# A change to a kernel

A Trainium2 kernel in Tile. Each change is traced through the code before it is run; then its result is given, and at the end why.

## The inputs

From the reference program:

~~~python
D_MODEL = 2048
BATCH = 1
SEQ = 256
DEPTH = 1
D_CONV = D_MODEL // 2
CONV_WIDTH = 3
N_HEADS = 16
N_KV_HEADS = 4
HEAD_DIM = 64
D_ATTN = N_HEADS * HEAD_DIM
D_KV = N_KV_HEADS * HEAD_DIM
WINDOW = 128
BLOCK = 128
ROPE_THETA = 10000.0
N_BRANCH = 2
D_FF = 5632
EPS = 1e-6
SPLIT_SIZES = (D_CONV, D_CONV, D_CONV, D_ATTN, D_KV, D_KV, D_MODEL, D_MODEL)
SPLIT_POINTS = tuple(int(p) for p in np.cumsum(SPLIT_SIZES)[:-1])
D_IN_PROJ = int(sum(SPLIT_SIZES))
kernel_name = "hybrid_gated_shortconv_swa_convffn"
_drawn_inputs = setup_inputs
def setup_inputs(seed: int = 0) -> dict:
    key = jax.random.key(seed)
    ks = jax.random.split(key, 16)
    f32 = jnp.float32
    def nrm(k, shape, fan_in):
        return jax.random.normal(k, shape, f32) * (fan_in ** -0.5)
    x = jax.random.normal(ks[0], (BATCH, SEQ, D_MODEL), f32)
    return {
        "x": x,
        "norm_mix_g": 1.0 + 0.02 * jax.random.normal(ks[1], (DEPTH, D_MODEL), f32),
        "w_in": nrm(ks[2], (DEPTH, D_MODEL, D_IN_PROJ), D_MODEL),
        "b_gate": 0.02 * jax.random.normal(ks[3], (DEPTH, N_BRANCH * D_MODEL), f32),
        "conv_a_w": nrm(ks[4], (DEPTH, CONV_WIDTH, D_CONV), CONV_WIDTH),
        "w_out_a": nrm(ks[5], (DEPTH, D_CONV, D_MODEL), D_CONV),
        "sink_logits": 0.5 * jax.random.normal(ks[6], (DEPTH, N_HEADS), f32),
        "w_o_attn": nrm(ks[7], (DEPTH, D_ATTN, D_MODEL), D_ATTN),
        "w_mix_out": nrm(ks[8], (DEPTH, D_MODEL, D_MODEL), D_MODEL),
        "norm_ffn_g": 1.0 + 0.02 * jax.random.normal(ks[9], (DEPTH, D_MODEL), f32),
        "ffn_w_up": nrm(ks[10], (DEPTH, D_MODEL, 2 * D_FF), D_MODEL),
        "ffn_conv_w": nrm(ks[11], (DEPTH, CONV_WIDTH, 2 * D_FF), CONV_WIDTH),
        "ffn_conv_b": 0.02 * jax.random.normal(ks[12], (DEPTH, 2 * D_FF), f32),
        "ffn_w_down": nrm(ks[13], (DEPTH, D_FF, D_MODEL), D_FF),
        "norm_final_g": 1.0 + 0.02 * jax.random.normal(ks[14], (D_MODEL,), f32),
    }
def setup_inputs(seed=0):
    import zlib
    import numpy as np
    out = dict(_drawn_inputs(seed))
    spreads = {}
    factors = {'norm_mix_g': 2.88,
     'b_gate': 8.0,
     'sink_logits': 64.0,
     'norm_ffn_g': 12.908,
     'ffn_conv_b': 13.439,
     'norm_final_g': 7.759}
    for name, (base, spread) in spreads.items():
        noise = np.random.default_rng([zlib.crc32(name.encode()), seed]).standard_normal(out[name].shape)
        drawn = base * np.exp(spread * noise) if base else spread * noise
        out[name] = __import__('jax').numpy.asarray(drawn.astype(out[name].dtype))
    for name, factor in factors.items():
        out[name] = (out[name] * factor).astype(out[name].dtype)
    return out
~~~

## The kernel

This version passes the check below.

~~~python
from contextlib import ExitStack
import concourse.bass as bass
import concourse.tile as tile
from concourse import mybir
from concourse._compat import with_exitstack
F32 = mybir.dt.float32
F32R = mybir.dt.float32r
AF = mybir.ActivationFunctionType
ALU = mybir.AluOpType
AX = mybir.AxisListType
PSUM = bass.MemoryType.PSUM
P = 128
D = 2048
T = 256
KT = D // P
D_CONV = 1024
HEADS = 16
HD = 64
D_FF = 5632
FT = D_FF // P
EPS = 1e-6
WINDOW = 128
THETA = 10000.0
CH = 8
QUAD = 4
WIDE = 6
V_GFFN = 0
V_GFIN = V_GFFN + KT
V_BGATE = V_GFIN + KT
V_CONVA = V_BGATE + 2 * KT
V_FCW = V_CONVA + 3 * 8
V_FCB = V_FCW + 3 * 2 * FT
V_SINK = V_FCB + 2 * FT
V_END = V_SINK + HEADS
C_COS = 0
C_SIN = C_COS + T
C_MASK = C_SIN + T
C_ID = C_MASK + T
C_END = C_ID + P
PAIRS = [(t, 4 + t) for t in range(4)] + [(8 + t, 12 + t) for t in range(4)]
@with_exitstack
def hybrid_block_kernel(
    ctx: ExitStack, tc: tile.TileContext, head, wide, xT, w_in, w_gate, w_oa, w_o, w_mix, w_up, w_dn, w_end, vec, cst, out
):
    nc = tc.nc
    ctx.enter_context(tc.manual_schedule())
    cpool = ctx.enter_context(tc.tile_pool(name="cpool", bufs=1))
    wpool = ctx.enter_context(tc.tile_pool(name="wpool", bufs=4))
    spool = ctx.enter_context(tc.tile_pool(name="spool", bufs=2))
    lin = ctx.enter_context(tc.tile_pool(name="lin", bufs=3, space=PSUM))
    aps = ctx.enter_context(tc.tile_pool(name="aps", bufs=1, space=PSUM))
    x = cpool.tile([P, KT, T], F32, tag="x", name="x")
    vt = cpool.tile([P, V_END], F32, tag="vt", name="vt")
    ones = cpool.tile([P, P], F32, tag="ones", name="ones")
    eps = cpool.tile([P, 1], F32, tag="eps", name="eps")
    nsink = cpool.tile([P, HEADS], F32, tag="nsink", name="nsink")
    def col(i):
        return vt[:, i : i + 1]
    def by_half(a):
        return a.rearrange("p (s h t) -> p h s t", s=2, h=2)
    box = {}
    def lazy(key, make):
        if key not in box:
            box[key] = make()
        return box[key]
    due, active = [], []
    now, count = [0], [0]
    def at(n, fn):
        due.append((n, count[0], fn))
        count[0] += 1
    def later(n, fn):
        at(now[0] + n, fn)
    def begin(fn, *args):
        g = fn(*args)
        if hasattr(g, "send") and next(g, 0) != 0:
            active.append(g)
    def step():
        for g in list(active):
            if next(g, 0) == 0:
                active.remove(g)
    def finish():
        while active:
            step()
    def run_due():
        step()
        while True:
            ready = sorted(d for d in due if d[0] <= now[0])
            if not ready:
                return
            due.remove(ready[0])
            begin(ready[0][2])
    FETCH, HI, LO = 6, 3, 2
    TURNS, BEHIND = (1, 5, 9, 15), {"s": (1, 5), "ptp": (1, 5), "av": (1, 4)}
    pairs = [0]
    order = {"due": None, "turned": set()}
    def turns(which=TURNS):
        order["due"], order["turned"] = which, set()
    bank_tags = {}
    taken = [0]
    def quad_banks():
        q = taken[0] % 3
        taken[0] += 1
        where = [(aps, "s0"), (aps, "s1")], [(aps, "tp2"), (aps, "av")], [(lin, "ps"), (lin, "ps")]
        return [pool.tile([P, QUAD * P], F32, tag=tag, name="pq") for pool, tag in where[q]]
    def run(groups):
        chunks = []
        for size, jobs, wide in groups:
            n = jobs[0][1]
            if wide:
                for k in range(n):
                    chunks.append((None, [(job, k) for job in jobs], wide))
                continue
            for k0 in range(0, n, size):
                k1 = min(n, k0 + size)
                for job in jobs:
                    w = job[0][:, k0:k1].rearrange("p k (q f) -> p (k q) f", f=P)
                    chunks.append((w, [(job, k) for k in range(k0, k1)], None))
        raws, his, los, banks = {}, {}, {}, {}
        was_quad = [False]
        def size(c):
            w, blocks, _ = chunks[c]
            return len(blocks) if w is None else w.shape[1]
        def pieces(c):
            n = size(c)
            return ((0, 2), (2, n)) if c < 3 else ((0, n),)
        def fetch(c):
            w, blocks, pre = chunks[c]
            if pre is not None:
                raws[c] = pre(0, c)
            else:
                raw = wpool.tile([P, CH, P], F32, tag="raw", name="raw", bufs=5)
                nc.sync.dma_start(raw[:, : w.shape[1], :], w)
                raws[c] = lambda a, b, raw=raw: raw[:, a:b, :]
        def high(c):
            _, blocks, pre = chunks[c]
            if pre is not None:
                pre(1, c)
            (_, _, _, _, *kind), k0 = blocks[0]
            if kind == ["halves"]:
                last = lazy("last", lambda: cpool.tile([P, FT, P], F32R, tag="B", name="last"))
                his[c] = last[:, k0 : k0 + len(blocks), :]
            else:
                his[c] = wpool.tile([P, CH, P], F32R, tag="whi", name="whi")
            for a, b in pieces(c):
                nc.scalar.copy(his[c][:, a:b, :], raws[c](a, b))
            if pre is not None:
                pre(2, c)
        def low(c):
            _, blocks, pre = chunks[c]
            if pre is not None:
                pre(3, c)
            los[c] = wpool.tile([P, CH, P], F32R, tag="wlo", name="wlo", bufs=3)
            raw = raws.pop(c)
            for a, b in pieces(c):
                nc.vector.tensor_tensor(los[c][:, a:b, :], raw(a, b), his[c][:, a:b, :], op=ALU.subtract)
        nxt = 0
        for c, (_, blocks, _) in enumerate(chunks):
            while nxt <= c + FETCH:
                for fn, i in ((fetch, nxt), (high, nxt - FETCH + HI), (low, nxt - FETCH + LO)):
                    if 0 <= i < len(chunks):
                        fn(i)
                nxt += 1
            hi, lo = his.pop(c), los.pop(c)
            ended = []
            for i, (job, k) in enumerate(blocks):
                _, n, rhs, epi, *kind = job
                if kind == ["quad"]:
                    if k == 0:
                        banks[id(job)] = quad_banks()
                        was_quad[0] = True
                    a, last = rhs(k), k == n - 1
                    wh, wl = (
                        w[:, QUAD * i : QUAD * i + QUAD, :].rearrange("p q f -> p (q f)") for w in (hi, lo)
                    )
                    for h, ps in enumerate(banks[id(job)]):
                        ah, al = (a[:, o + h * P : o + h * P + P] for o in (0, T))
                        nc.tensor.matmul(ps, ah, wh, start=k == 0, stop=False)
                        nc.tensor.matmul(ps, al, wh, start=False, stop=False)
                        nc.tensor.matmul(ps, ah, wl, start=False, stop=last)
                    if last:
                        ended.append(job)
                    continue
                if was_quad[0]:
                    was_quad[0] = False
                    turns()
                if k == 0:
                    tag = bank_tags.get(id(job))
                    pool = aps if tag else lin
                    banks[id(job)] = pool.tile([P, 2 * T], F32, tag=tag or "ps", name="ps")
                ps = banks[id(job)]
                a, last, half = rhs(k), k == n - 1, bool(kind and k)
                if order["due"] and n >= KT:
                    order["turned"] = {pairs[0] + d for d in order["due"]}
                    order["due"] = None
                turned = half or pairs[0] in order["turned"]
                assert half or not turned or k
                pairs[0] += 1
                both = by_half(ps)[:, 0] if half else ps
                moving = by_half(a)[:, 0] if half else a
                products = [
                    lambda: nc.tensor.matmul(both, hi[:, i, :], moving, start=k == 0, stop=last and turned),
                    lambda: nc.tensor.matmul(
                        ps[:, 0:T], lo[:, i, :], a[:, 0:T], start=False, stop=last and not turned
                    ),
                ]
                for product in reversed(products) if turned else products:
                    product()
                if last:
                    ended.append(job)
            now[0] += 1
            run_due()
            for job in ended:
                begin(job[3], banks.pop(id(job)))
        finish()
    def split(dst, src):
        nc.scalar.copy(dst[:, 0:T], src)
        yield 1
        nc.vector.tensor_tensor(dst[:, T : 2 * T], src, dst[:, 0:T], op=ALU.subtract)
    def gsplit_hi(dst, src, g):
        nc.scalar.mul(dst[:, 0:T], src, g)
    def gsplit_lo(dst, src, g):
        nc.vector.scalar_tensor_tensor(dst[:, T : 2 * T], src, g, dst[:, 0:T], op0=ALU.mult, op1=ALU.subtract)
    def total(ps, dst=None):
        b = ev.tile([P, T], F32, tag="evb", name="evb")
        nc.scalar.copy(b, ps[:, T : 2 * T])
        yield 1
        if dst is None:
            dst = ev.tile([P, T], F32, tag="evt", name="evt")
        nc.vector.tensor_tensor(dst, ps[:, 0:T], b, op=ALU.add)
        return dst
    S = 32
    def by_block_of_tokens(a):
        return a.rearrange("p (h a i) -> p h a i", h=2, a=4)
    under_way = [0]
    def quad(*epis, stage, bufs):
        def go(banks):
            while under_way[0] >= bufs:
                yield 1
            under_way[0] += 1
            pool = stage()
            d = pool.tile([P, 4, 2, QUAD * S], F32, tag="qd", name="qd", bufs=bufs)
            for h, ps in enumerate(banks):
                nc.vector.transpose(d[:, :, h, :], ps)
                yield 1
            f = pool.tile([P, 4, 2, QUAD, S], F32, tag="qf", name="qf", bufs=bufs)
            for a in range(4):
                for b in range(4):
                    nc.sync.dma_start(
                        f[S * b : S * b + S, a].rearrange("p h m i -> p (h m i)"),
                        d[S * a : S * a + S, b].rearrange("p h x -> p (h x)"),
                    )
            for _ in range(2):
                yield 1
            for m, epi in enumerate(epis):
                begin(epi, f[:, :, :, m, :].rearrange("p a h i -> p h a i"))
                yield 1
            under_way[0] -= 1
        return go
    rr = {}
    def inv_rms(parts, r, pool, tag="tp"):
        n = r.shape[-1]
        acc = aps.tile([P, 2 * T], F32, tag=tag, name="nps")[:, 0:n]
        for i, a in enumerate(parts):
            nc.tensor.matmul(acc, ones, a, start=i == 0, stop=i == len(parts) - 1)
        yield 1
        r0 = spool.tile([P, T], F32, tag="sq", name="r0")[:, 0:n]
        nc.scalar.activation(r0, acc, AF.Ln, bias=eps)
        v = pool.tile([P, T], F32, tag="evt", name="nv")[:, 0:n]
        nc.vector.tensor_scalar(v, acc, EPS, None, op0=ALU.add)
        nc.scalar.activation(r0, r0, AF.Exp, scale=-0.5)
        yield 1
        t = spool.tile([P, T], F32, tag="evs", name="nt", bufs=3)[:, 0:n]
        nc.vector.tensor_tensor(t, r0, r0, op=ALU.mult)
        nc.vector.scalar_tensor_tensor(t, t, -0.5, v, op0=ALU.mult, op1=ALU.mult)
        nc.vector.scalar_tensor_tensor(r, t, 1.5, r0, op0=ALU.add, op1=ALU.mult)
    def new_r(name):
        rr["r"] = cpool.tile([P, T], F32, tag="r", name=name)
        return rr["r"]
    def conv3(dst, src, w0, w1, w2, bias):
        if bias is None:
            nc.scalar.mul(dst, src, w1)
        else:
            nc.scalar.activation(dst, src, AF.Identity, bias=bias, scale=w1)
        yield 1
        nc.vector.scalar_tensor_tensor(dst[:, 1:T], src[:, 0 : T - 1], w0, dst[:, 1:T], op0=ALU.mult, op1=ALU.add)
        nc.vector.scalar_tensor_tensor(
            dst[:, 0 : T - 1], src[:, 1:T], w2, dst[:, 0 : T - 1], op0=ALU.mult, op1=ALU.add
        )
    def sumsq(k, src, acc):
        sq = spool.tile([P, T], F32, tag="sq", name="sq") if k else acc
        nc.gpsimd.tensor_tensor(sq, src, src, op=ALU.mult)
        if k:
            nc.gpsimd.tensor_tensor(acc, acc, sq, op=ALU.add)
    p0 = ctx.enter_context(ExitStack())
    p1 = p0.enter_context(tc.tile_pool(name="p1", bufs=1))
    ev = p0.enter_context(tc.tile_pool(name="ev", bufs=2))
    HEAD = KT + 4 * P
    hd = p1.tile([P, HEAD], F32, tag="hd", name="hd")
    ct = p1.tile([P, C_END], F32, tag="ct", name="ct")
    ident = ct[:, C_ID : C_ID + P]
    hb = p1.tile([P, WIDE, P], F32, tag="hb", name="hb")
    wm = p1.tile([P, 2 * T], F32R, tag="wm", name="wm")
    nc.vector.memset(wm.bitcast(F32), 1.0)
    nc.vector.memset(ones, 1.0 / D)
    nc.vector.memset(eps, EPS)
    xs = cpool.tile([P, KT, 2 * T], F32R, tag="A", name="xs")
    warm = aps.tile([P, 2 * T], F32, tag="tp", name="warm")
    for _ in range(11):
        nc.tensor.matmul(warm, wm[:, 0:P], wm, start=True, stop=True)
    sq1 = cpool.tile([P, KT, T], F32, tag="B", name="sq1")
    xk = {}
    def by_block(a):
        return a.rearrange("p (b t) -> p b t", t=P)
    def pre_x(stage, k):
        if stage == 0:
            if k == 0:
                nc.sync.dma_start(hd, head[:, :HEAD])
                nc.scalar.dma_start(hb, by_block(head[:, HEAD:]))
                first = by_block(hd[:, KT:])
                xk[0], xk[1] = first[:, 0:2, :], hb[:, 4:6, :]
                return lambda a, b: first[:, 2 + a : 2 + b, :] if b <= 2 else hb[:, a - 2 : b - 2, :]
            raw = wpool.tile([P, CH, P], F32, tag="raw", name="raw", bufs=5)
            x0 = 2 if k == 1 else 0
            nc.sync.dma_start(raw[:, x0:, :], wide[k, :, x0:, :])
            if k > 1:
                xk[k] = raw[:, 0:2, :]
            if k == KT - 1:
                nc.sync.dma_start(ct, cst)
                nc.sync.dma_start(vt, vec)
            return lambda a, b: raw[:, 2 + a : 2 + b, :]
        g, hi, lo = hd[:, k : k + 1], by_block(xs[:, k, 0:T]), by_block(xs[:, k, T : 2 * T])
        if stage == 1:
            if k >= 3:
                nc.scalar.mul(hi, xk[k], g)
        elif stage == 2:
            for i in (k - 1, k)[0 if k else 1 : 2 if k == KT - 1 else 1]:
                nc.scalar.square(by_block(sq1[:, i, :]), xk[i])
        else:
            if k < 3:
                nc.vector.tensor_scalar(hi, xk[k], g, None, op0=ALU.mult)
            nc.vector.scalar_tensor_tensor(lo, xk.pop(k), g, hi, op0=ALU.mult, op1=ALU.subtract)
            q = {9: 4, 13: 8}.get(k)
            if q is not None:
                nc.vector.tensor_tensor(sq1[:, 0:4, :], sq1[:, 0:4, :], sq1[:, q : q + 4, :], op=ALU.add)
        return None
    cs = {}
    def r1():
        nc.vector.tensor_tensor(sq1[:, 0:4, :], sq1[:, 0:4, :], sq1[:, 12:16, :], op=ALU.add)
        for n in (2, 1):
            nc.vector.tensor_tensor(sq1[:, 0:n, :], sq1[:, 0:n, :], sq1[:, n : 2 * n, :], op=ALU.add)
        yield 1
        yield 1
        yield from inv_rms([sq1[:, 0, :]], new_r("r1"), ev)
        for name, c in (("cos", C_COS), ("sin", C_SIN)):
            cs[name] = ct[:, c : c + T]
            nc.vector.tensor_tensor(cs[name], cs[name], rr["r"], op=ALU.mult)
        nc.vector.tensor_scalar(nsink, vt[:, V_SINK : V_SINK + HEADS], -1.0, None, op0=ALU.mult)
    def scaled(ps, dst=None):
        t = yield from total(ps)
        if dst is None:
            dst = spool.tile([P, T], F32, tag="evs", name="evs", bufs=3)
        nc.vector.tensor_tensor(dst, t, rr["r"], op=ALU.mult)
        return dst
    def scaled_quad(f):
        dst = spool.tile([P, T], F32, tag="evs", name="evs", bufs=3)
        nc.vector.tensor_tensor(by_block_of_tokens(dst), f, by_block_of_tokens(rr["r"]), op=ALU.mult)
        return dst
    qs = p1.tile([P, 4, 2, 2, T], F32R, tag="qs", name="qs")
    kh = p1.tile([P, 2, 2, T], F32R, tag="kh", name="kh")
    kl = p1.tile([P, 2, 2, T], F32R, tag="kl", name="kl")
    vtok = p1.tile([P, 2, T], F32, tag="vtok", name="vtok")
    def rope(raw):
        yield 1
        rot = p1.tile([P, 2, T], F32, tag="rot", name="rot")
        rcos = p1.tile([P, 2, T], F32, tag="rcos", name="rcos")
        for s, d in ((32, 0), (0, 32), (96, 64), (64, 96)):
            nc.sync.dma_start(rot[d : d + 32], raw[s : s + 32])
        for i in range(2):
            nc.vector.tensor_tensor(rcos[:, i, :], raw[:, i, :], cs["cos"], op=ALU.mult)
        yield 1
        yield 1
        two = p1.tile([P, 2, 2, T], F32, tag="two", name="two")
        for i in range(2):
            nc.vector.tensor_tensor(rot[:, i, :], rot[:, i, :], cs["sin"], op=ALU.mult)
        nc.vector.tensor_tensor(rcos, rcos, rot, op=ALU.add)
        yield 1
        for e in range(2):
            for d in range(2):
                nc.sync.dma_start(two[64 * d : 64 * d + 64, e], rcos[64 * e : 64 * e + 64])
        yield 1
        yield 1
        return two
    def rope_k(raw):
        two = yield from rope(raw)
        nc.scalar.copy(kh, two)
        yield 1
        nc.vector.tensor_tensor(kl, two, kh, op=ALU.subtract)
    def rope_q(raw, t):
        two = yield from rope(raw)
        q = qs[:, t // 2]
        nc.scalar.copy(q, two)
        yield 1
        for e in range(2):
            h = slice(64 - 64 * e, 128 - 64 * e)
            nc.vector.tensor_tensor(q[h, e], two[h, e], q[h, e], op=ALU.subtract)
    def epi_qk(i, ps):
        if i % 2 == 0:
            box["qk"] = p1.tile([P, 2, T], F32, tag="qkraw", name="qkraw", bufs=2)
        raw = box["qk"]
        yield from total(ps, raw[:, i % 2, :])
        if i == 1:
            yield from rope_k(raw)
        elif i % 2 == 1:
            yield from rope_q(raw, i - 3)
    def epi_v(i, ps):
        v = p1.tile([P, T], F32, tag="vraw", name="vraw", bufs=2)
        yield from scaled(ps, v)
        for _ in range(3 + 3 * i):
            yield 1
        tp = aps.tile([P, 2, T], F32, tag="tp", name="vtp")
        for b in range(2):
            nc.tensor.transpose(tp[:, b, 0:P], v[:, b * P : (b + 1) * P], ident)
        yield 1
        nc.scalar.copy(vtok[:, :, i * P : (i + 1) * P], tp[:, :, 0:P])
    probs = {}
    mask = ct[:, C_MASK : C_MASK + T]
    def att_scores(t, e):
        kv = t // 4
        sc = aps.tile([P, 2, T], F32, tag=f"s{e}", name=f"s{e}")
        for n in range(2):
            q = qs[:, t // 2, e, t % 2, n * P : (n + 1) * P]
            nc.tensor.matmul(sc[:, n, :], q, kh[:, e, kv, :], start=True, stop=False)
            nc.tensor.matmul(sc[:, n, :], q, kl[:, e, kv, :], start=False, stop=True)
        h = PAIRS[t][e]
        sink, ns = col(V_SINK + h), nsink[:, h : h + 1]
        flat = sc.rearrange("p n t -> p (n t)")
        nc.vector.tensor_tensor(flat[:, P : 3 * P], flat[:, P : 3 * P], mask, op=ALU.add)
        st = p1.tile([P, 8], F32, tag="st", name="st", bufs=4)
        mx, nm, den, es = (st[:, 2 * i : 2 * i + 2] for i in range(4))
        nc.vector.tensor_reduce(mx, sc, axis=AX.X, op=ALU.max, negate=True)
        nc.vector.tensor_scalar(nm, mx, HD**-0.5, ns, op0=ALU.mult, op1=ALU.min)
        yield 1
        p = p1.tile([P, 2, T], F32, tag="p", name="p", bufs=3)
        for n in range(2):
            nc.scalar.activation(
                p[:, n, :], sc[:, n, :], AF.Exp, bias=nm[:, n : n + 1], scale=HD**-0.5, accum_out=den[:, n : n + 1]
            )
        nc.scalar.activation(es, nm, AF.Exp, bias=sink)
        yield 1
        nc.vector.tensor_tensor(den, den, es, op=ALU.add)
        nc.vector.reciprocal(den, den)
        for n in range(2):
            nc.scalar.mul(p[:, n, :], p[:, n, :], den[:, n : n + 1])
        probs[t, e] = p
    def att_turn(t, e):
        p = probs.pop((t, e))
        tp = aps.tile([P, 2, T], F32, tag=("tp", "tp2")[e], name="ptp")
        for b in range(2):
            for n in range(2):
                nc.tensor.transpose(tp[:, b, n * P : (n + 1) * P], p[:, n, b * P : (b + 1) * P], ident)
        yield 1
        pT = p1.tile([P, 2, T], F32, tag="pT", name="pT", bufs=2)
        nc.scalar.copy(pT, tp)
        probs[t, e] = pT
    def att_out(t):
        kv = t // 4
        o = aps.tile([P, 2 * T], F32, tag="av", name="av")
        pT = [probs.pop((t, e)) for e in range(2)]
        for b in range(2):
            for e in range(2):
                v0 = 128 * kv + 64 * e
                nc.tensor.matmul(
                    o[64 * e : 64 * e + 64, 0:T], vtok[:, b, v0 : v0 + HD], pT[e][:, b, :], start=b == 0, stop=b == 1
                )
        yield 1
        yield from split(box["B"][:, 8 + t, :], o[:, 0:T])
    conv = {}
    def epi_conv(j, what, ps):
        z = p1.tile([P, T], F32, tag="cvz", name=f"cv{what}", bufs=4)
        conv[what] = z
        yield from scaled(ps, z)
        if what == "v":
            u = conv["c"]
            nc.vector.tensor_tensor(u, u, z, op=ALU.mult)
            yield 1
            y = p1.tile([P, T], F32, tag="cvz", name="cvy", bufs=4)
            conv["y"] = y
            yield from conv3(y, u, col(V_CONVA + j), col(V_CONVA + 8 + j), col(V_CONVA + 16 + j), None)
        elif what == "b":
            y = conv["y"]
            nc.vector.tensor_tensor(y, y, z, op=ALU.mult)
            yield 1
            yield from split(box["B"][:, j, :], y)
    xr = lambda k: xs[:, k, :]
    def start_b():
        box["B"] = cpool.tile([P, 16, 2 * T], F32R, tag="B", name="ya_att")
    def after(n, epi):
        def go(ps):
            for _ in range(n):
                yield 1
            yield from epi(ps)
        return go
    def qk(i):
        return lambda ps: epi_qk(i, ps)
    def cv(j, what):
        return lambda ps: epi_conv(j, what, ps)
    first = [
        (None, KT, xr, qk(0)),
        (None, KT, xr, qk(1)),
        (None, KT, xr, after(1, lambda ps: epi_v(0, ps))),
        (None, KT, xr, after(1, lambda ps: epi_v(1, ps))),
        (None, KT, xr, after(2, cv(0, "c"))),
        (None, KT, xr, after(3, cv(0, "v"))),
    ]
    assert len(first) == WIDE
    for job, tag in zip(first[2:], ("tp2", "s0", "s1", "av")):
        bank_tags[id(job)] = tag
    at(4, turns)
    at(14, r1)
    groups = [(None, first, pre_x)]
    def single(w, n, rhs, epi, size=CH):
        return (size, [(w, n, rhs, epi)], None)
    rest = [qk(2 + i) for i in range(8)] + [cv(0, "b")] + [cv(j, what) for j in range(1, 8) for what in "cvb"]
    for i, epi in enumerate(rest):
        groups.append(single(w_in[i], KT, xr, epi))
    at(20, start_b)
    for i in range(4):
        at(40 + 4 * i, lambda i=i: nc.sync.dma_start(x[:, 4 * i : 4 * i + 4, :], xT[:, 4 * i : 4 * i + 4, :]))
    for t in range(10):
        def block(t=t):
            if t > 1:
                begin(att_out, t - 2)
            for e in range(2):
                if 0 < t < 9:
                    begin(att_turn, t - 1, e)
            for e in range(2):
                if t < 8:
                    begin(att_scores, t, e)
            if t:
                turns(BEHIND["s" if t < 8 else "ptp" if t < 9 else "av"])
        at(29 + 21 * t // 4, block)
    def start_gates():
        p0.close()
        return p0.enter_context(tc.tile_pool(name="p1b", bufs=1))
    stage1 = lambda: lazy("p1b", start_gates)
    def epi_gate(i, f):
        z = scaled_quad(f)
        yield 1
        gates = lazy("gates", lambda: stage1().tile([P, 2 * KT, T], F32, tag="gates", name="gates"))
        nc.scalar.activation(gates[:, i, :], z, AF.Sigmoid, bias=col(V_BGATE + i))
    def epi_ya(m, f):
        g = by_block_of_tokens(box["gates"][:, m, :])
        nc.vector.tensor_tensor(g, g, f, op=ALU.mult)
    merged = lambda: lazy("m", lambda: cpool.tile([P, KT, 2 * T], F32R, tag="A", name="ms"))
    hsplit = lambda: lazy("h", lambda: cpool.tile([P, KT, 2 * T], F32R, tag="B", name="hs"))
    def epi_yb(m, f):
        gates = box["gates"]
        t = gates[:, KT + m, :]
        nc.vector.tensor_tensor(by_block_of_tokens(t), by_block_of_tokens(t), f, op=ALU.mult)
        nc.vector.tensor_tensor(t, t, gates[:, m, :], op=ALU.add)
        yield 1
        yield from split(merged()[:, m, :], t)
    acc2 = spool.tile([P, T], F32, tag="acc", name="acc2", bufs=1)
    def epi_mix(m, f):
        xm = by_block_of_tokens(x[:, m, :])
        nc.vector.tensor_tensor(xm, xm, f, op=ALU.add)
        yield 1
        gsplit_hi(hsplit()[:, m, :], x[:, m, :], col(V_GFFN + m))
        sumsq(m, x[:, m, :], acc2)
        if m == KT - 1:
            later(3, r2)
        yield 1
        gsplit_lo(hsplit()[:, m, :], x[:, m, :], col(V_GFFN + m))
    def quads(w, n, rhs, epi, stage, tiles, side=1):
        jobs = []
        for q in range(len(tiles) // QUAD):
            four = [lambda f, t=t: epi(t, f) for t in tiles[QUAD * q : QUAD * q + QUAD]]
            jobs.append((w[q], n, rhs, quad(*four, stage=stage, bufs=2 if stage is stage1 else 1), "quad"))
        groups.append((1 if side > 1 else 2, jobs[:side], None))
        groups.extend((2, [job], None) for job in jobs[side:])
    quads(w_gate, KT, xr, epi_gate, stage1, range(2 * KT))
    quads(w_oa, 8, lambda k: box["B"][:, k, :], epi_ya, stage1, range(KT))
    quads(w_o, 8, lambda k: box["B"][:, 8 + k, :], epi_yb, stage1, range(KT))
    quads(w_mix, KT, lambda k: merged()[:, k, :], epi_mix, stage1, range(KT), side=2)
    def start_ffn():
        p0.close()
        box["p2"] = p0.enter_context(tc.tile_pool(name="p2", bufs=1))
        actA = cpool.tile([P, KT, 2 * T], F32R, tag="A", name="actA")
        actC = box["p2"].tile([P, FT - KT, 2 * T], F32R, tag="actC", name="actC")
        box["act"] = actA, actC
        return box["p2"]
    stage2 = lambda: lazy("ffn", start_ffn)
    def act(k):
        actA, actC = box["act"]
        return actA[:, k, :] if k < KT else actC[:, k - KT, :]
    half = {}
    def r2():
        nc.scalar.preload_act_table_set("natural_log_exp_and_others")
        yield from inv_rms([acc2], new_r("r2"), stage1())
    def epi_up(i, which, f):
        c = i + which * FT
        t = scaled_quad(f)
        yield 1
        p2 = box["p2"]
        y = p2.tile([P, T], F32, tag=f"up{which}", name=f"up{which}", bufs=2)
        yield from conv3(y, t, col(V_FCW + c), col(V_FCW + 2 * FT + c), col(V_FCW + 4 * FT + c), col(V_FCB + c))
        if which == 0:
            yield 1
            s = p2.tile([P, T], F32, tag="sg", name="sg", bufs=2)
            half[i] = s
            nc.scalar.activation(s, y, AF.Sigmoid)
            yield 1
            nc.vector.tensor_tensor(s, s, y, op=ALU.mult)
        else:
            s = half.pop(i)
            nc.vector.tensor_tensor(s, s, y, op=ALU.mult)
            yield 1
            yield from split(act(i), s)
    def epi_dn(m, ps):
        yield 1
        if m == 0:
            box["acc3"] = spool.tile([P, T], F32, tag="acc", name="acc3", bufs=1)
            nc.scalar.preload_act_table_set("natural_log_exp_and_others")
        h = x[:, m, :]
        if m < KT - QUAD:
            h4 = by_block_of_tokens(h)
            nc.vector.tensor_tensor(h4, h4, ps, op=ALU.add)
        else:
            for i in range(2):
                nc.vector.tensor_tensor(h, h, ps[:, i * T : i * T + T], op=ALU.add)
        sumsq(m, h, box["acc3"])
        nc.scalar.mul(h, h, col(V_GFIN + m))
    def finale(ps):
        m, H = KT - 1, T // 2
        acc, hi = box["acc3"], box["last"]
        more = lin.tile([P, 2 * T], F32, tag="ps", name="more")[:, 0:T]
        def second(a, b):
            for k in range(a, b):
                nc.tensor.matmul(more, hi[:, k, :], by_half(act(k))[:, 1], start=k == 1, stop=k == FT - 1)
        def cols(half):
            return slice(half * H, half * H + H)
        def add(half, part):
            h = x[:, m, cols(half)]
            nc.vector.tensor_tensor(h, h, part, op=ALU.add)
        sums = [aps.tile([P, 2 * T], F32, tag=tag, name="nps")[:, 0:H] for tag in ("tp", "av")]
        rs = [aps.tile([P, 2 * T], F32, tag=tag, name="r3")[:, 0:H] for tag in ("s0", "s1")]
        r = new_r("r3")
        ys = {}
        def sum_before(half):
            nc.tensor.matmul(sums[half], ones, acc[:, cols(half)], start=True, stop=False)
        def norm(half):
            h = x[:, m, cols(half)]
            sq = spool.tile([P, T], F32, tag="sq", name="sq")[:, 0:H]
            nc.scalar.square(sq, h)
            nc.tensor.matmul(sums[half], ones, sq, start=False, stop=True)
            ln = spool.tile([P, T], F32, tag="evs", name="ln", bufs=3)[:, 0:H]
            nc.scalar.activation(ln, sums[half], AF.Ln, bias=eps)
            v = box["p2"].tile([P, T], F32, tag="up0", name="nv", bufs=2)[:, 0:H]
            nc.vector.tensor_scalar(v, sums[half], EPS, None, op0=ALU.add)
            r0 = spool.tile([P, T], F32, tag="sq", name="r0")[:, 0:H]
            nc.scalar.activation(r0, ln, AF.Exp, scale=-0.5)
            nc.scalar.mul(h, h, col(V_GFIN + m))
            t = spool.tile([P, T], F32, tag="evs", name="nt", bufs=3)[:, 0:H]
            nc.vector.tensor_tensor(t, r0, r0, op=ALU.mult)
            nc.vector.scalar_tensor_tensor(t, t, -0.5, v, op0=ALU.mult, op1=ALU.mult)
            for dst in (rs[half], r[:, cols(half)]):
                nc.vector.scalar_tensor_tensor(dst, t, 1.5, r0, op0=ALU.add, op1=ALU.mult)
                yield 1
        def scale(half, a, b, eng, queue):
            if (half, a // CH) not in ys:
                ys[half, a // CH] = wpool.tile([P, CH, P], F32, tag="raw", name="y", bufs=5)
            y = ys[half, a // CH][:, a % CH : a % CH + b - a, :]
            by = rs[half] if eng is nc.vector else r[:, cols(half)]
            eng.tensor_tensor(y, x[:, a:b, cols(half)], by.unsqueeze(1).to_broadcast([P, b - a, H]), op=ALU.mult)
            queue.dma_start(out[half, :, a:b, :], y)
        add(0, by_half(ps)[:, 0, 0])
        add(0, by_half(ps)[:, 0, 1])
        second(1, 16)
        sum_before(0)
        for _ in norm(0):
            pass
        sum_before(1)
        second(16, FT)
        for i in range(2):
            add(1, by_half(ps)[:, 1, i])
        scale(0, 8, 12, nc.gpsimd, nc.sync)
        for a, b in ((0, 4), (4, 8)):
            scale(0, a, b, nc.vector, nc.sync)
        for i in range(2):
            add(1, more[:, i * H : i * H + H])
        scale(0, 12, 16, nc.vector, nc.sync)
        n = norm(1)
        next(n)
        scale(1, 0, 2, nc.vector, nc.sync)
        scale(1, 2, 4, nc.vector, nc.scalar)
        next(n)
        scale(1, 4, 8, nc.vector, nc.sync)
        scale(1, 8, 12, nc.vector, nc.scalar)
        scale(1, 12, 16, nc.gpsimd, nc.sync)
    up = [(i, which) for i in range(FT) for which in range(2)]
    quads(w_up, KT, lambda k: hsplit()[:, k, :], lambda t, f: epi_up(*t, f), stage2, up, side=2)
    quads(w_dn, FT, act, epi_dn, stage2, range(KT - QUAD))
    for m in range(KT - QUAD, KT - 1):
        groups.append(single(w_end[m - KT + QUAD], FT, act, lambda ps, m=m: epi_dn(m, ps)))
    groups.append((CH, [(w_end[QUAD - 1], FT, act, finale, "halves")], None))
    run(groups)
    assert not due, due
def _constants():
    import numpy as np
    half = HD // 2
    inv = np.float32(THETA) ** (-np.arange(half, dtype=np.float32) / np.float32(half))
    ang = (np.arange(T, dtype=np.float32)[:, None] * inv[None, :]).astype(np.float32).astype(np.float64)
    p = np.arange(P)
    c = np.zeros((P, C_END), np.float32)
    c[:, C_COS : C_COS + T] = np.cos(ang).T[p % half]
    sign = np.where(p % HD < half, -1.0, 1.0)[:, None]
    c[:, C_SIN : C_SIN + T] = sign * np.sin(ang).T[p % half]
    q, k = p[:, None], np.arange(P)[None, :]
    c[:, C_MASK : C_MASK + P] = np.where(k + P - q <= WINDOW, 0.0, -1e30)
    c[:, C_MASK + P : C_MASK + T] = np.where(q + P - k <= WINDOW, 0.0, -1e30)
    c[:, C_ID : C_ID + P] = np.eye(P)
    return c
def _layout(a):
    import numpy as np
    def tiles(w):
        k, n = w.shape
        return np.ascontiguousarray(w.reshape(k // P, P, n // P, P).transpose(2, 1, 0, 3))
    def quads(w):
        k, n = w.shape
        w = w.reshape(k // P, P, n // (QUAD * P), QUAD, 4, P // 4).transpose(2, 1, 0, 4, 3, 5)
        return np.ascontiguousarray(w).reshape(n // (QUAD * P), P, k // P, QUAD * P)
    def cols(v):
        return v.reshape(-1, P).T
    w = a["w_in"][0]
    cv, dc = 3 * D_CONV, D_CONV
    q0, k0, v0, g0 = cv, cv + 1024, cv + 1280, cv + 1536
    heads = [h for pair in PAIRS for h in pair]
    wide_order = list(range(k0, k0 + 256)) + list(range(v0, v0 + 256))
    wide_order += list(range(dc, dc + P)) + list(range(2 * dc, 2 * dc + P))
    order = []
    for h in heads:
        order += range(q0 + HD * h, q0 + HD * (h + 1))
    order += range(0, P)
    for j in range(1, 8):
        for base in (dc, 2 * dc, 0):
            order += range(base + P * j, base + P * (j + 1))
    up = []
    for i in range(FT):
        up += list(range(P * i, P * (i + 1))) + list(range(D_FF + P * i, D_FF + P * (i + 1)))
    att = [HD * h + d for h in heads for d in range(HD)]
    f32 = np.float32
    x = a["x"][0].T.reshape(KT, P, T).transpose(1, 0, 2)
    vec = np.concatenate(
        [
            cols(a["norm_ffn_g"][0]),
            cols(a["norm_final_g"]),
            cols(a["b_gate"][0]),
            cols(a["conv_a_w"][0]),
            cols(a["ffn_conv_w"][0]),
            cols(a["ffn_conv_b"][0]),
            np.broadcast_to(a["sink_logits"][0], (P, HEADS)),
        ],
        axis=1,
    )
    wide = np.concatenate([x.transpose(1, 0, 2), w[:, wide_order].reshape(KT, P, WIDE * P)], axis=2)
    return {
        "head": np.concatenate([cols(a["norm_mix_g"][0]), wide[0], wide[1, :, : 2 * P]], axis=1),
        "wide": wide.reshape(KT, P, CH, P),
        "xT": np.ascontiguousarray(x),
        "w_in": tiles(w[:, order]),
        "w_gate": quads(w[:, g0 : g0 + 2 * D]),
        "w_oa": quads(a["w_out_a"][0]),
        "w_o": quads(a["w_o_attn"][0][att, :]),
        "w_mix": quads(a["w_mix_out"][0]),
        "w_up": quads(a["ffn_w_up"][0][:, up]),
        "w_dn": quads(a["ffn_w_down"][0][:, : D - QUAD * P]),
        "w_end": tiles(a["ffn_w_down"][0][:, D - QUAD * P :]),
        "vec": np.ascontiguousarray(vec),
        "cst": _constants(),
    }
def kernel(**inputs):
    import numpy as _np
    import concourse.bacc as _bacc
    import concourse.tile as _tile
    from concourse.bass_utils import run_bass_kernel_spmd as _run
    nc = _bacc.Bacc("TRN2", target_bir_lowering=False, num_devices=1)
    arrays, args = {}, []
    for name, a in _layout({k: _np.asarray(v) for k, v in inputs.items()}).items():
        arrays[f"in_{name}_dram"] = a
        args.append(nc.dram_tensor(f"in_{name}_dram", a.shape, F32, kind="ExternalInput").ap())
    args.append(nc.dram_tensor("out_0_dram", (2, P, KT, T // 2), F32, kind="ExternalOutput").ap())
    with _tile.TileContext(nc) as tc:
        hybrid_block_kernel(tc, *args)
    r = _run(nc, [arrays], core_ids=[0])
    o = r.results[0]["out_0_dram"]
    return _np.ascontiguousarray(o.transpose(0, 3, 2, 1)).reshape(1, T, D)
~~~

## The check

Each version is built for the chip and then run in the instruction-level simulator with its race detector on. The run must end, and the outputs must be finite and agree with the reference within bounds. A version can fail by a data race, a semaphore race, a deadlock, NaN or inf, wrong values, a read of memory that it has not written, or a refusal by the build. The simulator fills memory that was never written with NaN and refuses most reads of bytes that still belong to an earlier tile. Tile gives a tile its slot at its first write; tiles of one tag take their slots in the order in which the code first writes them, while other ready work may be reordered; a deadlock over slots is found when the kernel is built.

## Change 1, to the kernel above

~~~diff
--- before.py
+++ after.py
@@ -240,8 +240,9 @@
             pool = stage()
             d = pool.tile([P, 4, 2, QUAD * S], F32, tag="qd", name="qd", bufs=bufs)
             for h, ps in enumerate(banks):
+                if h:
+                    yield 1
                 nc.vector.transpose(d[:, :, h, :], ps)
-                yield 1
             f = pool.tile([P, 4, 2, QUAD, S], F32, tag="qf", name="qf", bufs=bufs)
             for a in range(4):
                 for b in range(4):
@@ -249,11 +250,12 @@
                         f[S * b : S * b + S, a].rearrange("p h m i -> p (h m i)"),
                         d[S * a : S * a + S, b].rearrange("p h x -> p (h x)"),
                     )
-            for _ in range(2):
+            for _ in range(4):
                 yield 1
             for m, epi in enumerate(epis):
                 begin(epi, f[:, :, :, m, :].rearrange("p a h i -> p h a i"))
-                yield 1
+                if m < 2:
+                    yield 1
             under_way[0] -= 1
         return go
     rr = {}
@@ -612,12 +614,16 @@
             yield 1
             nc.vector.tensor_tensor(s, s, y, op=ALU.mult)
         else:
+            while i not in half:
+                yield 1
+            yield 1
             s = half.pop(i)
             nc.vector.tensor_tensor(s, s, y, op=ALU.mult)
             yield 1
             yield from split(act(i), s)
     def epi_dn(m, ps):
-        yield 1
+        if m >= KT - QUAD:
+            yield 1
         if m == 0:
             box["acc3"] = spool.tile([P, T], F32, tag="acc", name="acc3", bufs=1)
             nc.scalar.preload_act_table_set("natural_log_exp_and_others")
~~~

### Trace

1. The hunks, in order.
   - In `go`, the yield moves from after each transpose to before the second. Touches `qd` and the quad's two PSUM banks.
   - `range(2)` becomes `range(4)` between the `qf` DMAs and the epilogues, and `yield 1` after an epilogue remains only for `m < 2`. Touches `qf`, `under_way`, and tags the epilogues use, among them `evs`, `up0`, `up1`, `sg`, `sq`.
   - `epi_up` with which=1 waits for `half[i]`, then yields once more. Touches `sg`.
   - `epi_dn` yields only for `m >= KT - QUAD`. Touches `x`, `acc`, `qf`.

2. Timetable of one `go`, counted in `step()` calls after its begin.
   - Before: transposes at 0 and 1, DMAs at 2, epilogues at 4, 5, 6, 7, `under_way` falls at 8.
   - After: transpose at 0; transpose and DMAs at 1; yields fill 1 to 4; epilogue 0 at 5, epilogue 1 at 6, epilogues 2 and 3 both at 7, where `under_way` also falls.

3. Can the next quad take `qd` or `qf` too early? All four `f` reads of gate, ya, yb, mix, up and dn occur in the epilogue's first `next`, hence by step 7, before `under_way[0] -= 1`. With `bufs=1` the next `go` writes `d` no sooner than that, and `f` one step later. This closes.

4. Can `half.pop(i)` fail or read too early? Take m=2 and m=3, both begun at s=7. At 9, which=1 finds no key and yields. At 10, which=0 stores `half[i]` and issues the sigmoid; which=1, later in `active`, sees the key and yields. At 11, which=0 multiplies by `y`, then which=1 pops and multiplies. The split runs at 12 and 13. The m=0/m=1 pair begins at 5 and 6, and pops at 9. No KeyError, and the product is complete before the split.

5. Do later matmuls read before the delayed writes?
   - `act(43)` is finished at 13, while `w_dn` reads k=43 in its 22nd chunk.
   - `hsplit` m=15 is finished at 9, while first-up k=15 is read in the 16th chunk.
   - `merged` m=15 is finished at 9 and read at the same distance.
   - `r2` is queued at 8, begins at 11 and ends at 13; the first up epilogue starts after 16.
   These orders hold.

6. Does `epi_dn` without its yield break? It still contains a yield for other m, so it stays a generator, and one `next` runs it whole. `acc3` is first written at m=0. The `sq` tiles (2 slots) are each written and consumed at once, so m=2 and m=3 in one step are harmless.

7. How many `evs` tiles are live? `scaled_quad` takes `tag="evs"` with `bufs=3` at each up epilogue's begin; `t` is last read by the two `scalar_tensor_tensor` lines of `conv3`, two steps later. Before: taken at 4, 5, 6, 7; m=0's last read is at 6, so the fourth take at 7 finds it traced.

8. After: takes fall at 5, 6, 7, 7, and m=0's last reads fall at 7. Which comes first inside step 7? `step` walks `list(active)`; `go` was appended at step 0 and epilogue 0 at step 5, so `go` runs first. It issues m=2's `nc.vector.tensor_tensor(by_block_of_tokens(dst), ...)` into the third slot, then m=3's into a fourth tile. Only afterwards does epilogue 0 resume and issue `scalar_tensor_tensor(dst[:, 1:T], src[...])` and its partner.

9. Slots: m=0 A, m=1 B, m=2 C, m=3 A again. The m=3 write must wait until A is released, which needs m=0's two reads. Both sit on the Vector engine behind the waiting write. The Trainium skill's VectorE queue is strict FIFO, so in the written order the write waits on instructions that cannot start.

10. Could the builder move m=0's ready reads ahead? A reordering scheduler could, since they need only `y` and `t`. The kernel enters `tc.manual_schedule()`, which names the written order as the schedule, and its staggering (`after(1)`, `after(2)`, `under_way`) fits that. Exact behaviour of that call is not printed.

11. Do gates meet the same shortage? `epi_gate` reads `z` one step after its take: m=0 at 6, before the step-7 takes. Three slots suffice, so the first up quad is the first place.

12. Forecast: the fourth `evs` take before the first tile's last Vector reads is present in every up quad, and under the written order is a slot cycle found while building. The remaining doubt is whether the builder may reorder. Nothing else found is at fault.

Verdict before the run: it deadlocks (chance of passing: 23 in 100).

### Result

The version deadlocked.

~~~text
DeadlockException: Deadlock detected!
Tile evs_6316 (needed by I-6317, InstTensorTensor from kernel.py::368) is waiting for a slot of tag 'evs' (without tag= or offset=, a tile's tag is its name) of pool 'spool' (bufs=3); all of that tag's slots are held by evs_6272, evs_6292, evs_6314.
If the tiles on a line above must be live at the same time, raise bufs= for their tag or give some of them another tag.
  line 798, in kernel: with _tile.TileContext(nc) as tc:
~~~

## Trying a fix

Steps 8 and 9 found it: I-6317 at line 368 needs a fourth `evs` tile, while evs_6272, evs_6292 and evs_6314 hold all of `bufs=3`. `if m < 2:` set it off. Epilogue 3 needs its own step; a fourth slot exceeds the FFN phase's SBUF space.

~~~diff
--- before.py
+++ after.py
@@ -255,5 +255,5 @@
             for m, epi in enumerate(epis):
                 begin(epi, f[:, :, :, m, :].rearrange("p a h i -> p h a i"))
-                if m < 2:
+                if m < 3:
                     yield 1
             under_way[0] -= 1
~~~

Takes fall at 5, 6, 7 and 8, so epilogue 0's last reads at 7 precede the fourth take. The yield after the last epilogue stays removed, and `under_way` falls at 8 as in the passing kernel. The risk is a late `act(43)`: the last up quad waits about 8 steps and finishes 13 later, at 21, while `w_dn` reads k=43 in its 22nd chunk. That margin of one step is thin but holds. Chance of passing: 88 in 100.

The patched version passed the check.

The run confirms that a separate step for epilogue 3 cures the slot wait; the patched version was not run on a chip. It gives up the shared last step: `under_way` falls at 8. "Epilogue 3 needs its own step" is too strong: four `evs` slots, paid for by `sq` at `bufs=1`, are by the code another place to mend. "about 8 steps" and "at 21" are 7 and 20, as `side=2` ends the first two jobs one chunk apart, so the margin before the 22nd chunk is two steps and not one.

## Why change 1 failed

The deciding rule is that a tile waits for a slot of its tag until an earlier tile's last readers are done, and those readers must not stand behind the waiting write in the scheduled order. The message and the code give it. Before the change a yield followed every epilogue, so tile 0's last reads at step 6 came ahead of the fourth take at 7, and three slots were enough.

On a chip. The build stops while the instructions are being ordered, so no program exists and nothing reaches a chip.

The trace in hindsight. The forecast was right, by the real cause; steps 8 and 9 decided it and hold. Step 5 is wrong where it says "first-up k=15 is read in the 16th chunk": with `side=2` the first two jobs alternate chunks of one k, so that read is in the 31st, and the `merged` distance is 31 too; its conclusion stands with more room. Step 10 rested on a guess about `manual_schedule`; the result settles that no reordering freed the slot in this build. That the first up quad is where it stopped remains likely.

To carry over. When a change removes a yield between staggered epilogues that share a tag, list takes and last reads step by step, including the order of generators within one step, and compare the live tiles at each take with `bufs`.
